# A change to a kernel

A Trainium2 kernel in Tile. Each change is traced through the code before it is run; then its result is given, and at the end why.

## The inputs

From the reference program:

~~~python
D_MODEL = 1024
BATCH = 1
SEQ = 256
DEPTH = 2
CTX_LEN = 256
GRID_W = 64
EPS = 1e-6
HALF = 0.5
D_FF = 2816
N_ADA = 9
CONV_CH = 384
CONV_K = 31
N_HEADS = 8
Q_LORA = 384
KV_LORA = 256
QK_NOPE = 64
QK_ROPE = 32
V_DIM = 64
ROPE_AXIS = QK_ROPE // 2
ROPE_BASE = 10000.0
ATTN_SCALE = (QK_NOPE + QK_ROPE) ** -0.5
Q_BLOCK = 128
FOURIER_GROUPS = 4
FOURIER_GROUP_CH = 128
FOURIER_WIDTH = FOURIER_GROUPS * FOURIER_GROUP_CH
MIX_WIDTH = 2 * CONV_CH + Q_LORA + KV_LORA + QK_ROPE + FOURIER_WIDTH
N_BRANCH = 3
kernel_name = 'hybrid_conv_mla_fourier_dit_block'
~~~

The reference program's inputs, by name, type and shape:

~~~text
x: float32 [1, 256, 1024]
c: float32 [1, 1024]
ctx: float32 [1, 256, 1024]
c_ctx: float32 [1024]
w_ada: float32 [2, 1024, 9216]
b_ada: float32 [2, 9216]
g_ffn1: float32 [2, 1024]
w1_ffn1: float32 [2, 1024, 2816]
w3_ffn1: float32 [2, 1024, 2816]
w2_ffn1: float32 [2, 2816, 1024]
g_mix: float32 [2, 1024]
w_in: float32 [2, 1024, 1952]
w_dw: float32 [2, 31, 384]
b_dw: float32 [2, 384]
ln_g_conv: float32 [2, 384]
ln_b_conv: float32 [2, 384]
w_pw_conv: float32 [2, 384, 1024]
b_pw_conv: float32 [2, 1024]
g_qnorm: float32 [2, 384]
w_uq: float32 [2, 384, 768]
g_kvnorm: float32 [2, 256]
w_ukv: float32 [2, 256, 1024]
w_o_mla: float32 [2, 512, 1024]
w_fourier: float32 [2, 512, 1024]
b_fourier: float32 [2, 1024]
w_bgate: float32 [2, 1024, 3072]
b_bgate: float32 [2, 3072]
w_out: float32 [2, 1024, 1024]
g_ffn2: float32 [2, 1024]
w1_ffn2: float32 [2, 1024, 2816]
w3_ffn2: float32 [2, 1024, 2816]
w2_ffn2: float32 [2, 2816, 1024]
g_final: float32 [1024]
~~~

## The kernel

This version passes the check below. Parts that the changes do not touch are left out, as marked.

~~~python
from contextlib import ExitStack
import numpy as np
import concourse.bass as bass
import concourse.tile as tile
from concourse import mybir
from concourse.masks import make_identity
F32 = mybir.dt.float32
F32R = mybir.dt.float32r
AF = mybir.ActivationFunctionType
ALU = mybir.AluOpType
PSUM = bass.MemoryType.PSUM
P = 128
D = 1024
KD = D // P
S = 256
T = 2 * S
DEPTH = 2
DFF = 2816
MF = DFF // P
MH = MF // 2
NH = 8
NOPE = 64
ROPE = 32
QKD = NOPE + ROPE
VD = 64
CONV_CH = 384
CONV_K = 31
Q_LORA = 384
KV_LORA = 256
FG = 4
FW = 512
EPS = 1e-6
SCALE = QKD ** -0.5
LAT, CTX = 0, 1
BLK = 8
_ROT = np.array([a * 16 + (1 - b) * 8 + c for a in range(2) for b in range(2) for c in range(8)])
_O_CONV, _O_CQ = 0, 2 * CONV_CH
_O_CKV = _O_CQ + Q_LORA
_O_KR = _O_CKV + KV_LORA
_O_F = _O_KR + ROPE
Z_ORDER = ["a0", "t0", "a1", "t1", "a2", "t2", "ckv0", "ckv1", "kr", "cq0", "cq1", "cq2"]
def _vec_layout():
    at, n = {}, 0
    for name, w in [
        ("g_ffn1", 8), ("g_mix", 8), ("g_ffn2", 8), ("b_ada", 72), ("b_dw", 3), ("w_dw", 93),
        ("ln_g", 3), ("ln_b", 3), ("b_pw", 8), ("g_q", 3), ("g_kv", 2), ("b_four", 8), ("b_bg", 24),
    ]:
        at[name] = (n, w)
        n += w
    return at, n
VEC, NVEC = _vec_layout()
def _blocks_of(w, cols=None):
    k, m = w.shape
    return w.reshape(k // P, P, m // P, P).transpose(2, 0, 1, 3)
def _pack_layer(i, l):
    seq = {}
    def put(name, blocks):
        b = np.asarray(blocks).reshape(-1, P, P)
        out = []
        for g in range(0, len(b), BLK):
            part = b[g : g + BLK]
            out.append(part.transpose(1, 0, 2).reshape(P, -1))
        seq[name] = out
    for f in ("ffn1", "ffn2"):
# ... lines 65 to 103 left out
def _pack_ada(i, l):
    w = i["w_ada"][l].reshape(D, 9, KD, P)
    return np.ascontiguousarray(w.transpose(1, 2, 3, 0)[2 if l == 0 else 0 :])
def _pack_ada_first(i):
    w = i["w_ada"][0].reshape(4, 2, P, 9, 4, 2, P)[:, :, :, :2]
    return np.ascontiguousarray(w.transpose(4, 0, 2, 1, 5, 3, 6)).reshape(4, 4, P, D)
def _cols(v):
    return v.reshape(-1, P).T
def _pack_vecs(i, l):
    out = np.zeros((P, NVEC), np.float32)
    def put(name, a):
        at, w = VEC[name]
        out[:, at : at + w] = a
    for k, n in [("g_ffn1", "g_ffn1"), ("g_mix", "g_mix"), ("g_ffn2", "g_ffn2"), ("b_ada", "b_ada"), ("b_dw", "b_dw"),
                 ("ln_g", "ln_g_conv"), ("ln_b", "ln_b_conv"), ("b_pw", "b_pw_conv"), ("g_q", "g_qnorm"),
                 ("g_kv", "g_kvnorm"), ("b_four", "b_fourier"), ("b_bg", "b_bgate")]:
        put(k, _cols(i[n][l]))
    w = i["w_dw"][l].reshape(CONV_K, 3, P).transpose(2, 1, 0).reshape(P, 93)
    put("w_dw", w)
    return out
def _constants():
# ... lines 125 to 133 left out
    col = np.tile(np.arange(64, dtype=np.float32), rows)
    inv = (1.0 / (np.float32(10000.0) ** (np.arange(8, dtype=np.float32) * np.float32(2.0) / np.float32(16.0)))).astype(np.float32)
    ar, ac = row[:, None] * inv, col[:, None] * inv
    a = np.concatenate([ar, ar, ac, ac], axis=1).astype(np.float32)
    sign = np.tile(np.repeat([-1.0, 1.0], 8), 2)
    rope = np.zeros((P, S), np.float32)
    rope[NOPE : NOPE + ROPE] = np.cos(a.astype(np.float64)).T
    rope[NOPE + ROPE :] = (np.sin(a.astype(np.float64)) * sign).T
    rope[:NOPE] = 1.0
    ctx = np.zeros((P, S), np.float32)
    ctx[:QKD] = 1.0
    return four, np.concatenate([rope, ctx], axis=1)
class Kern:
    def __init__(self, ctx, tc, nc, ap, offs):
        self.tc, self.nc, self.ap, self.offs = tc, nc, ap, offs
        pool = lambda name, bufs, **k: ctx.enter_context(tc.tile_pool(name=name, bufs=bufs, **k))
        self.cp = pool("const", 1)
        self.rawp = pool("raw", 3)
        self.whp = pool("wh", 5)
        self.wlp = pool("wl", 5)
        self.bp = pool("blk", 1)
        self.sp = pool("small", 3)
        self.pmm = pool("pmm", 8, space=PSUM)
        self.n = 0
        self.ahead = {}
        self.later = []
    BUFS = {"hid": 26, "kq": 4, "kt": 4, "tmp": 6, "cv": 3, "sq": 6, "ptmp": 2}
    def blk(self, tag, shape=(P, T), dt=F32, **k):
        self.n += 1
        return self.bp.tile(list(shape), dt, tag=tag, name=f"{tag}_{self.n}", bufs=self.BUFS[tag])
    def pair(self, dt=F32R):
        t = self.blk("kq", (P, 2, T), dt)
        return t[:, 0], t[:, 1]
    def small(self, shape, tag):
        self.n += 1
        return self.sp.tile(list(shape), F32, tag=tag, name=f"{tag}_{self.n}")
    def mm(self):
        self.n += 1
        return self.pmm.tile([P, T], F32, tag="mm", name=f"mm_{self.n}")
    def load(self, l, name, g):
        return self.ahead.pop((l, name, g), None) or self.fetch(l, name, g)
    def prefetch(self, *groups):
        for key in groups:
            self.ahead[key] = self.fetch(*key)
    def fetch(self, l, name, g):
        nc = self.nc
        off, ncol = self.offs[l][name][g]
        self.n += 1
        raw = self.rawp.tile([P, ncol], F32, tag="raw", name=f"raw_{self.n}", padded_shape=[P, 1024])
        src = self.ap[f"w{l}"][off : off + P * ncol].rearrange("(p n) -> p n", p=P)
        nc.sync.dma_start(out=raw, in_=src)
        return self.split_w(raw, ncol)
    def split_w(self, raw, ncol):
        nc = self.nc
        self.n += 1
        wh = self.whp.tile([P, ncol], F32R, tag="wh", name=f"wh_{self.n}", padded_shape=[P, 1024])
        wl = self.wlp.tile([P, ncol], F32R, tag="wl", name=f"wl_{self.n}", padded_shape=[P, 1024])
        a = nc.scalar.copy(out=wh, in_=raw)
        b = nc.vector.tensor_sub(out=wl, in0=raw, in1=wh.bitcast(F32))
        self.split = a.ins, b.ins
        return wh, wl
    def blocks(self, l, name, first=0):
        for g in range(first, len(self.offs[l][name])):
            ncol = self.offs[l][name][g][1]
            wh, wl = self.load(l, name, g)
            for b in range(ncol // P):
                yield wh[:, b * P : (b + 1) * P], wl[:, b * P : (b + 1) * P]
    def acc(self, *sums):
        nc = self.nc
        n = len(sums[0][1])
        for k in range(n):
            for out, terms in sums:
                (lh, ll), (rh, rl) = terms[k]
                nc.tensor.matmul(out, lh, rh, start=k == 0, stop=False)
                nc.tensor.matmul(out, lh, rl, start=False, stop=False)
                nc.tensor.matmul(out, ll, rh, start=False, stop=k == n - 1)
                self.pass_by(3 * rh.shape[-1])
    def after(self, cols, key, f):
        self.later.append([cols, key, f])
    def pass_by(self, cols):
        for e in list(self.later):
            e[0] -= cols
            if e[0] <= 0 and e in self.later:
                self.later.remove(e)
                e[2]()
    def need(self, key):
        while True:
            es = [e for e in self.later if e[1] == key]
            if not es:
                return
            for e in es:
                self.later.remove(e)
                e[2]()
    def split_from(self, src, hi, lo):
        self.nc.scalar.copy(out=hi, in_=src)
        self.nc.vector.tensor_sub(out=lo, in0=src, in1=hi.bitcast(F32))
    def add_square(self, acc, src):
        sq = self.blk("sq", (P, S))
        self.nc.scalar.activation(out=sq, in_=src, func=AF.Square)
        if acc is None:
            return sq
        self.nc.vector.tensor_add(out=acc, in0=acc, in1=sq)
        return acc
    def roots(self, accs, n, d):
        nc, nb = self.nc, n // P
        ps = self.mm()
        for tb in range(nb):
            for i, acc in enumerate(accs):
                nc.tensor.matmul(ps[:, tb : tb + 1], acc[:, tb * P : (tb + 1) * P], self.ones[:, 0:1], start=i == 0, stop=i == len(accs) - 1)
        with self.tc.high_priority():
            ms = self.small([P, 4], "ms")
            nc.vector.tensor_scalar(out=ms[:, :nb], in0=ps[:, :nb], scalar1=1.0 / d, scalar2=EPS, op0=ALU.mult, op1=ALU.add)
            r = self.small([P, 4], "r")
            nc.gpsimd.tensor_tensor(out=r[:, :nb], in0=ms[:, :nb], in1=self.mhalf[:, :nb], op=ALU.pow)
            diag = self.blk("sq", (P, S)) if n == S else self.blk("tmp")
            for tb in range(nb):
                nc.vector.tensor_scalar_mul(diag[:, tb * P : (tb + 1) * P], self.ident, r[:, tb : tb + 1])
        return ps, diag
    def spread(self, ps, diag, n):
        self.nc.tensor.matmul(ps[:, :n], self.ones, diag[:, :n], start=True, stop=True)
        return ps[:, :n]
    def rstd_of(self, accs, d):
        return self.spread(*self.roots(accs, S, d), S)
    def scale_only(self, kb, a, b):
        nc = self.nc
        h, hi, lo = self.h[kb][:, :S], self.uh[kb], self.ul[kb]
        bc = b[:, kb : kb + 1].to_broadcast([P, 2])
        nc.scalar.copy(out=hi[:, S : S + 2], in_=bc)
        nc.vector.tensor_sub(out=lo[:, S : S + 2], in0=bc, in1=hi[:, S : S + 2].bitcast(F32))
        nc.scalar.activation(out=hi[:, :S], in_=h, func=AF.Copy, scale=a[:, kb : kb + 1])
        nc.vector.scalar_tensor_tensor(out=lo[:, :S], in0=h, scalar=a[:, kb : kb + 1], in1=hi[:, :S].bitcast(F32), op0=ALU.mult, op1=ALU.subtract)
    SUMS, ROOTS = 4500, 6500
    def chain(self, key, accs, n, d, use, wait=1):
        def root():
            ps, diag = self.roots(accs, n, d)
            def rest():
                r = self.spread(ps, diag, n)
                with self.tc.high_priority():
                    use(r)
            self.after(wait * self.ROOTS, key, rest)
        self.after(wait * self.SUMS, key, root)
    def norm_mod(self, s, accs, a, b):
        def use(r):
            for kb in range(KD):
                self.modulate(s, kb, r, a, b)
        self.chain(("u", s), accs, S, D, use)
    def modulate(self, s, kb, r, a, b):
        nc = self.nc
        cs = slice(s * S, (s + 1) * S)
        y = self.blk("sq", (P, S))
        nc.vector.scalar_tensor_tensor(out=y, in0=self.h[kb][:, cs], scalar=a[:, kb : kb + 1], in1=r, op0=ALU.mult, op1=ALU.mult)
        hi, lo = self.uh[kb][:, cs], self.ul[kb][:, cs]
        if kb % 3 == 2:
            nc.scalar.activation(out=y, in_=y, func=AF.Identity, bias=b[:, kb : kb + 1])
            nc.scalar.copy(out=hi, in_=y)
            nc.gpsimd.tensor_sub(out=lo, in0=y, in1=hi.bitcast(F32))
        else:
            nc.scalar.activation(out=hi, in_=y, func=AF.Identity, bias=b[:, kb : kb + 1])
            nc.vector.scalar_tensor_tensor(out=lo, in0=y, scalar=b[:, kb : kb + 1], in1=hi.bitcast(F32), op0=ALU.add, op1=ALU.subtract)
    def u(self, kb, cols):
        return self.uh[kb][:, cols], self.ul[kb][:, cols]
    def ada_steps(self, todo):
        nc = self.nc
        cb = []
        for s in (LAT, CTX):
            t = self.blk("kt", (P, D))
            nc.sync.dma_start(out=t, in_=self.ap["crow"][s : s + 1, :].to_broadcast([P, D]))
            cb.append(t)
        for t in cb:
            nc.scalar.activation(out=t, in_=t, func=AF.Silu)
        junk = self.blk("kt", (P, D))
        for l, p in todo:
            m = self.mod[l % 2][p]
            streams = [LAT] if l == DEPTH - 1 and p > 4 else [LAT, CTX]
            for b in range(KD):
                raw = self.blk("kq", (P, D))
                nc.gpsimd.dma_start(out=raw, in_=self.ap[f"ada{l}"][p - (2 if l == 0 else 0), b])
                for s in streams:
                    nc.vector.scalar_tensor_tensor(
                        out=junk, in0=raw, scalar=1.0, in1=cb[s], op0=ALU.mult, op1=ALU.mult, accum_out=m[:, s, b : b + 1]
                    )
                if b < KD - 1:
                    yield
            bv = self.vec(l, "b_ada")[:, p * KD : (p + 1) * KD]
            for s in streams:
                nc.vector.tensor_add(out=m[:, s], in0=m[:, s], in1=bv)
                if p in (1, 4, 7):
                    g = self.vec(l, {1: "g_ffn1", 4: "g_mix", 7: "g_ffn2"}[p])
                    nc.vector.scalar_tensor_tensor(out=m[:, s], in0=m[:, s], scalar=1.0, in1=g, op0=ALU.add, op1=ALU.mult)
                if p in (2, 8):
                    nc.vector.tensor_scalar_mul(m[:, s], m[:, s], 0.5)
            yield
    def start_ada(self, todo):
        self.bg = self.ada_steps(todo)
        self.bg_rate = KD * len(todo) / (2 * MH + 2 * KD - 4)
        self.bg_due = 0.0
    def finish_ada(self):
        for _ in self.bg:
            pass
    def lead_in(self):
        nc = self.nc
        sums = self.blk("tmp")
        nc.scalar.activation(out=sums, in_=self.h[0], func=AF.Square)
        for kb in range(1, KD):
            sq = self.blk("tmp")
            nc.scalar.activation(out=sq, in_=self.h[kb], func=AF.Square)
            nc.vector.tensor_add(out=sums, in0=sums, in1=sq)
        shift, scale = self.mod[0][0], self.mod[0][1]
        bsh = self.vec(0, "b_ada")[:, :KD]
        bsc = self.cp.tile([P, KD], F32, name="bsc")
        nc.vector.tensor_scalar_add(bsc, self.vec(0, "b_ada")[:, KD : 2 * KD], 1.0)
        gain = self.vec(0, "g_ffn1")
        ps = [[self.mm(), self.mm()] for _ in range(2)]
        ws = []
        def product(m, ks):
            for j in range(2):
                wh, wl = ws[m][j]
                for k in ks:
                    c = slice(k * P, (k + 1) * P)
                    for i, (w, x) in enumerate(((wh, self.uh[k]), (wh, self.ul[k]), (wl, self.uh[k]))):
                        nc.tensor.matmul(ps[m][j], w[:, c], x, start=k == 0 and i == 0, stop=k == KD - 1 and i == 2)
        def sums_of(q):
            pa = self.mm()
            for part in range(4):
                raw = self.blk("kq", (P, D))
                nc.sync.dma_start(out=raw, in_=self.ap["ada_first"][q, part])
                for k2 in range(2):
                    kb = 2 * part + k2
                    for j in range(4):
                        c = k2 * 4 * P + j * P
                        nc.tensor.matmul(pa[32 * j : 32 * j + 32, :P], self.cs[:, kb, :], raw[:, c : c + P], start=kb == 0, stop=kb == KD - 1)
            return pa
        def vectors(q, pa):
            row = self.blk("sq", (P, S))
            nc.scalar.copy(out=row[:, :P], in_=pa[:, :P])
            nc.tensor.transpose(pa[:, P : 2 * P], row[:, :P], self.ident)
            for j in range(2):
                kb = 2 * q + j
                c = slice(kb, kb + 1)
                at = P + 64 * j
                nc.vector.tensor_scalar(out=scale[:, :, kb], in0=pa[:, at + 32 : at + 34], scalar1=bsc[:, c], scalar2=gain[:, c], op0=ALU.add, op1=ALU.mult)
                nc.vector.tensor_scalar(out=shift[:, :, kb], in0=pa[:, at : at + 2], scalar1=bsh[:, c], scalar2=None, op0=ALU.add)
            for j in range(2):
                for s in (LAT, CTX):
                    self.modulate(s, 2 * q + j, rs[s], scale[:, s], shift[:, s])
        def weights(m):
            ws.append([self.fetch(0, "ffn1_in", 2 * m + j) for j in range(2)])
        def vectors_after_weights(q, pa):
            a, b = self.split
            with self.tc.issue_after(a), self.tc.issue_after(b):
                vectors(q, pa)
        pa = sums_of(0)
        r = self.spread(*self.roots([sums], T, D), T)
        rs = [r[:, :S], r[:, S:]]
        weights(0)
        vectors_after_weights(0, pa)
        pa = sums_of(1)
        weights(1)
        vectors_after_weights(1, pa)
        product(0, (0, 1))
        product(1, (0, 1))
        vectors(2, sums_of(2))
        product(0, (2, 3))
        pa = sums_of(3)
        product(1, (2, 3))
        vectors(3, pa)
        for ks in ((4, 5), (6, 7)):
            product(0, ks)
            product(1, ks)
        return ps
    def vec(self, l, name):
        at, w = VEC[name]
        return self.vecs[l][:, at : at + w]
    def background(self, n=1):
        self.bg_due += n * self.bg_rate
        while self.bg_due >= 1:
            if self.mark is None:
                next(self.bg, None)
            else:
                with self.tc.issue_after(self.mark.ins):
                    next(self.bg, None)
            self.bg_due -= 1
    def resid(self, ps, kb, s, gate):
        cs = slice(s * S, (s + 1) * S)
        h = self.h[kb]
        self.mark = self.nc.vector.scalar_tensor_tensor(
            out=h[:, cs], in0=ps, scalar=gate[:, s, kb : kb + 1], in1=h[:, cs], op0=ALU.mult, op1=ALU.add
        )
    def out_proj(self, l, name, nk, rhs, streams, gate, norm=None, ahead=(), each=None):
        it = self.blocks(l, name)
        lasts = []
        tail = 0 if norm is None else ((3 if nk == KD else 2) if len(streams) == 2 else 1)
        acc = {s: [None] for s in streams}
        def after(m, s):
            if norm is not None:
                h = self.h[m][:, s * S : (s + 1) * S]
                if m < KD - 1:
                    acc[s][0] = self.add_square(acc[s][0], h)
                elif each is not None or s == CTX:
                    acc[s].append(self.add_square(None, h))
                else:
                    sq = self.blk("sq", (P, S))
                    self.nc.gpsimd.tensor_mul(out=sq, in0=h, in1=h)
                    acc[s].append(sq)
            if each is not None:
                each(m)
        for m in range(KD):
            w = [next(it) for _ in range(nk)]
            if m >= KD - tail:
                lasts.append((m, w))
                continue
            cols = slice(0, S * len(streams))
            ps = self.mm()
            self.acc((ps[:, cols], [(w[k], (rhs[k][0][:, cols], rhs[k][1][:, cols])) for k in range(nk)]))
            for s in streams:
# ... lines 449 to 454 left out
        for s in streams:
            cols = slice(s * S, (s + 1) * S)
            for m, w in lasts:
                ps = self.mm()
                self.acc((ps[:, :S], [(w[k], (rhs[k][0][:, cols], rhs[k][1][:, cols])) for k in range(nk)]))
                with self.tc.high_priority():
# ... lines 461 to 464 left out
    def ffn(self, l, f, streams, norm, ahead, lead=None, r=None, each=None):
# ... lines 466 to 469 left out
        for half in range(2):
            g = []
            def part(w, hid, cols, side_by_side):
                n = cols.stop - cols.start
                p1, p3 = self.mm(), self.mm()
                if r is not None:
                    n, cols = n + 2, slice(cols.start, cols.stop + 2)
                pair = [(p[:, :n], [(w[k][j], self.u(k, cols)) for k in range(KD)]) for j, p in enumerate((p1, p3))]
                if side_by_side:
# ... lines 479 to 482 left out
                if r is not None:
                    self.need("r")
                (gate_of if r is None else gate_late)(p1, p3, hid, cols)
            def gate_late(p1, p3, hid, cols):
                t, t3, b = self.blk("tmp", (P, S)), self.blk("sq", (P, S)), self.small([P, 4], "ms")
                nc.vector.tensor_tensor(out=t, in0=p1[:, :S], in1=r, op=ALU.mult)
                for j, p in enumerate((p1, p3)):
                    nc.vector.tensor_copy(out=b[:, j : j + 1], in_=p[:, S : S + 1])
                nc.scalar.activation(out=t, in_=t, func=AF.Silu, bias=b[:, 0:1])
                nc.vector.tensor_tensor(out=t3, in0=p3[:, :S], in1=r, op=ALU.mult)
                nc.vector.scalar_tensor_tensor(out=t, in0=t3, scalar=b[:, 1:2], in1=t, op0=ALU.add, op1=ALU.mult)
                self.split_from(t, hid[0][:, :S], hid[1][:, :S])
            def gate_of(p1, p3, hid, cols):
                n = cols.stop - cols.start
                t = self.blk("tmp", (P, n))
                nc.scalar.activation(out=t, in_=p1[:, :n], func=AF.Silu)
                self.mark = nc.vector.tensor_tensor(out=t, in0=p3[:, :n], in1=t, op=ALU.mult)
                self.split_from(t, hid[0][:, cols], hid[1][:, cols])
            m = 0
            for p1, p3 in lead or ():
                g.append((self.blk("hid", dt=F32R), self.blk("hid", dt=F32R)))
                gate_of(p1, p3, g[m], slice(0, nt))
                m += 1
            lead = None
            while m < MH:
                n = 2 if len(streams) == 2 and half == 0 and m == 0 else 1
                ws = []
                for _ in range(n):
                    w1 = [next(it) for _ in range(KD)]
                    w3 = [next(it) for _ in range(KD)]
                    ws.append(list(zip(w1, w3)))
                    g.append((self.blk("hid", dt=F32R), self.blk("hid", dt=F32R)))
                for i, cols in enumerate([slice(s * S, (s + 1) * S) for s in streams] if n == 2 else [slice(0, nt)]):
                    for s in streams[i : i + 1] if n == 2 else streams:
                        self.need(("u", s))
                    for j in range(n):
                        part(ws[j], g[m + j], cols, m == 0 and j == 0 and half == 0)
                m += n
                self.background(n)
            self.out_proj(l, f"{f}_out{half}", MH, g, streams, gate, norm if half else None, ahead if half else (), each if half else None)
    def zproj(self, l, name, cols):
        w = list(self.blocks(l, "z_" + name))
        ps = self.mm()
        n = cols.stop - cols.start
        self.acc((ps[:, :n], [(w[k], self.u(k, cols)) for k in range(KD)]))
        return ps[:, :n]
    def conv_steps(self, l, v, acc, ns):
# ... lines 530 to 532 left out
        mid = CONV_K // 2
        grid = lambda t: t[:, : ns * S].rearrange("p (s t) -> p s t", s=ns)
        order = [mid] + [k for k in range(CONV_K) if k != mid]
        def tap(j, k, helper):
# ... lines 537 to 542 left out
            elif helper:
                tmp = grid(self.blk("ptmp"))[:, :, lo:hi]
                nc.gpsimd.tensor_scalar(out=tmp, in0=src, scalar1=c, scalar2=self.zero, op0=ALU.mult, op1=ALU.add)
                nc.gpsimd.tensor_add(out=dst, in0=dst, in1=tmp)
            else:
                nc.vector.scalar_tensor_tensor(out=dst, in0=src, scalar=c, in1=dst, op0=ALU.mult, op1=ALU.add)
        def steps(blocks, helper):
            for k in order:
                for j in blocks:
                    tap(j, k, helper)
                    yield
        return steps((0, 1), False), steps((2,), True)
    def conv_norm(self, l, acc, ns, out):
        nc, n = self.nc, ns * S
        cols = slice(0, n)
        out += [(self.blk("hid", dt=F32R), self.blk("hid", dt=F32R)) for _ in range(3)]
        lg, lb = self.vec(l, "ln_g"), self.vec(l, "ln_b")
        tot = self.blk("tmp")
        nc.vector.tensor_add(out=tot[:, cols], in0=acc[0][:, cols], in1=acc[1][:, cols])
        nc.vector.tensor_add(out=tot[:, cols], in0=tot[:, cols], in1=acc[2][:, cols])
        def use(r):
            for j in range(3):
                y = acc[j][:, cols]
                nc.vector.tensor_tensor(out=y, in0=y, in1=r, op=ALU.mult)
                nc.scalar.activation(out=y, in_=y, func=AF.Silu, scale=lg[:, j : j + 1], bias=lb[:, j : j + 1])
                self.split_from(y, out[j][0][:, cols], out[j][1][:, cols])
        def centre():
            ps = self.mm()
            nc.tensor.matmul(ps[:, cols], self.ones, tot[:, cols], start=True, stop=True)
            with self.tc.high_priority():
                sums = self.blk("tmp")
                for j in range(3):
                    nc.vector.scalar_tensor_tensor(
                        out=acc[j][:, cols], in0=ps[:, cols], scalar=-1.0 / CONV_CH, in1=acc[j][:, cols], op0=ALU.mult, op1=ALU.add
                    )
                    if j == 0:
                        nc.scalar.activation(out=sums[:, cols], in_=acc[j][:, cols], func=AF.Square)
                        continue
                    sq = self.blk("tmp")
                    nc.scalar.activation(out=sq[:, cols], in_=acc[j][:, cols], func=AF.Square)
                    nc.vector.tensor_add(out=sums[:, cols], in0=sums[:, cols], in1=sq[:, cols])
            self.chain("conv", [sums], n, CONV_CH, use, wait=1.5)
        self.after(self.SUMS, "conv", centre)
    def lora_norm(self, l, z, gname, n, key):
        nc = self.nc
        out = [(self.blk("hid", dt=F32R), self.blk("hid", dt=F32R)) for _ in z]
        def use(r):
            for j, b in enumerate(z):
                g = self.vec(l, gname)[:, j : j + 1]
                nc.vector.scalar_tensor_tensor(out=b[:, :n], in0=b[:, :n], scalar=g, in1=r, op0=ALU.mult, op1=ALU.mult)
                self.split_from(b[:, :n], out[j][0][:, :n], out[j][1][:, :n])
        with self.tc.high_priority():
            acc = self.blk("tmp")
            nc.scalar.activation(out=acc[:, :n], in_=z[0][:, :n], func=AF.Square)
            for b in z[1:]:
                sq = self.blk("tmp")
                nc.scalar.activation(out=sq[:, :n], in_=b[:, :n], func=AF.Square)
                nc.vector.tensor_add(out=acc[:, :n], in0=acc[:, :n], in1=sq[:, :n])
        self.chain(key, [acc], n, len(z) * P, use, wait=1.8)
        return out
    def rope_keys(self, src):
        nc = self.nc
        lo, hi = slice(NOPE, QKD), slice(QKD, P)
        f = self.blk("tmp")
        nc.scalar.copy(out=f[lo, S:], in_=src[lo, S:])
        t = self.blk("sq", (P, S))
        nc.vector.tensor_tensor(out=f[lo, :S], in0=src[lo, :S], in1=self.rope[lo, :S], op=ALU.mult)
        nc.vector.tensor_tensor(out=t[lo, :], in0=src[hi, :S], in1=self.rope[hi, :S], op=ALU.mult)
        nc.vector.tensor_add(out=f[lo, :S], in0=f[lo, :S], in1=t[lo, :])
        kt = []
        for _ in range(4):
            t = self.blk("kt", (P, 2, T), F32R)
            kt.append((t[:, 0], t[:, 1]))
        kr = kt[0]
        for rows in (lo, hi):
            nc.scalar.copy(out=kr[0][rows], in_=f[lo])
            nc.vector.tensor_sub(out=kr[1][rows], in0=f[lo], in1=kr[0][lo].bitcast(F32))
        for to in kt[1:]:
            for dst, src in zip(to, kr):
                nc.gpsimd.tensor_scalar(
                    out=dst[NOPE:], in0=src[NOPE:].bitcast(F32), scalar1=self.one[NOPE:], scalar2=self.zero[NOPE:], op0=ALU.mult, op1=ALU.add
                )
        return kt
    def scores(self, u):
        nc, nk = self.nc, u["nkb"] * P
        (qh, ql), (kh, kl) = u["q"], u["k"]
        ps = self.mm()
        qc = slice(u["s"] * S + u["qb"] * P, u["s"] * S + (u["qb"] + 1) * P)
        kc = slice(u["key0"], u["key0"] + nk)
        self.acc((ps[:, :nk], [((qh[:, qc], ql[:, qc]), (kh[:, kc], kl[:, kc]))]))
        nb = self.small([P, 1], "nb")
        self.top = nc.vector.reduce_max(out=nb, in_=ps[:, :nk], axis=mybir.AxisListType.X, negate=True)
        p = self.blk("tmp" if nk > S else "sq", (P, nk))
        sm = self.small([P, 1], "sm")
        self.exp = nc.scalar.activation(out=p, in_=ps[:, :nk], func=AF.Exp, bias=nb, accum_out=sm)
# ... lines 638 to 641 left out
    def turn(self, u):
        nkb, qb, p = u["nkb"], u["qb"], u["p"]
        if qb == 0:
            self.n += 1
            pool, tag = (self.whp, "wh") if u["hh"] == 0 else (self.wlp, "wl")
            u["pt"].append(pool.tile([P, 4 * S], F32, tag=tag, name=f"pt{tag}_{self.n}").rearrange("p (k q) -> p k q", q=S))
        pp = self.mm()
        for kb in range(nkb):
            self.nc.tensor.transpose(pp[:, kb * P : (kb + 1) * P], p[:, kb * P : (kb + 1) * P], self.ident)
        src = pp[:, : nkb * P].rearrange("p (k q) -> p k q", q=P)
        self.nc.scalar.copy(out=u["pt"][0][:, :nkb, qb * P : (qb + 1) * P], in_=src)
    def values(self, pair, vals):
        po = self.mm()
        u = pair[0]
        b0, nk = u["key0"] // P, u["nkb"]
        for kb in range(nk):
            for h in pair:
                rows = slice(h["hh"] * VD, (h["hh"] + 1) * VD)
                c = slice(h["pr"] * P + rows.start, h["pr"] * P + rows.stop)
                self.nc.tensor.matmul(po[rows, :S], vals[b0 + kb][:, c], h["pt"][0][:, kb], start=kb == 0, stop=kb == nk - 1)
            self.pass_by(4 * S)
        cs = slice(u["s"] * S, (u["s"] + 1) * S)
        self.split_from(po[:, :S], u["o"][0][:, cs], u["o"][1][:, cs])
    def attention(self, l, last, streams, cols, kvn, cqn, kt, vals, first, fill, ahead, each):
        nc = self.nc
        att, units, done = [], [], {}
        ks, qs, wbs = {}, {}, {}
        def load_pair(pr):
            wbs[pr] = list(self.blocks(l, f"qk{pr}"))
        def keys(pr):
            wb = wbs[pr]
            pk = self.mm()
            self.acc((pk, [(wb[6 + k], kvn[k]) for k in range(2)]))
            for hh in range(2):
                kh, kl = kt[(2 * pr + hh) % 4]
                self.split_from(pk[hh * NOPE : (hh + 1) * NOPE], kh[:NOPE], kl[:NOPE])
                ks[2 * pr + hh] = (kh, kl)
            att.append((self.blk("hid", dt=F32R), self.blk("hid", dt=F32R)))
        def queries(pr, hh):
            wb = wbs[pr]
            pq = self.mm()
            self.acc((pq[:, cols], [(wb[hh * 3 + k], (cqn[k][0][:, cols], cqn[k][1][:, cols])) for k in range(3)]))
            qf = self.blk("tmp")
            nc.vector.tensor_tensor(out=qf[:, cols], in0=pq[:, cols], in1=self.rope[:, cols], op=ALU.mult)
            qh, ql = self.pair()
            self.split_from(qf[:, cols], qh[:, cols], ql[:, cols])
            qs[2 * pr + hh] = (qh, ql)
        for pr in range(NH // 2):
            for hh in range(2):
                for s in streams:
                    pt = []
                    for qb in range(2):
                        units.append({"pr": pr, "hh": hh, "s": s, "qb": qb, "nkb": 4 if s == LAT else 2, "key0": 0 if s == LAT else S, "pt": pt})
        per = len(units) // NH
        load_pair(0)
# ... lines 697 to 701 left out
        for i in range(len(units) + lag + 1):
            if i < len(units):
                u = units[i]
                h = 2 * u["pr"] + u["hh"]
                u["q"], u["k"], u["o"] = qs[h], ks[h], att[u["pr"]]
                self.scores(u)
                each(i)
                at = i % per
                if at == 0 and u["hh"] == 0 and u["pr"] + 1 < NH // 2:
                    load_pair(u["pr"] + 1)
                if u["pr"] + 1 == NH // 2 and u["hh"] == 0 and at == 0:
                    self.prefetch(ahead)
                if at == max(0, per - 4) and u["hh"] == 1 and u["pr"] + 1 < NH // 2:
                    keys(u["pr"] + 1)
                if at == max(0, per - 3) and 0 < h + 1 < NH and h + 1 not in qs:
                    queries((h + 1) // 2, (h + 1) % 2)
            if i >= len(units) and fill:
                fill.pop(0)()
            if 0 <= i - lag < len(units):
                self.turn(units[i - lag])
            j = i - lag - 1
            if 0 <= j < len(units) and units[j]["qb"] == 1:
                u = units[j]
                key = u["pr"], u["s"]
                done.setdefault(key, []).append(u)
                if len(done[key]) == 2:
                    self.values(done[key], vals)
# ... lines 729 to 731 left out
    def mixer(self, l, last, norm, each=None):
        nc = self.nc
        streams = [LAT] if last else [LAT, CTX]
        ns = len(streams)
        cols = slice(0, ns * S)
        full = slice(0, T)
        ckv = list(self.pair(F32))
        cq = list(self.pair(F32)) + [self.blk("tmp")]
        heads = [("ckv0", ckv[0], [LAT, CTX]), ("ckv1", ckv[1], [LAT, CTX]), ("cq0", cq[0], streams)]
        ws = [list(self.blocks(l, "z_" + name)) for name, _, _ in heads]
        for s in (LAT, CTX):
            self.need(("u", s))
            cl = slice(s * S, (s + 1) * S)
            for part in (slice(0, 2), slice(2, 3)):
                todo = [(dst, w) for (_, dst, of), w in zip(heads[part], ws[part]) if s in of]
                if not todo:
                    continue
                ps = [self.mm() for _ in todo]
                self.acc(*[(q[:, :S], [(w[k], self.u(k, cl)) for k in range(KD)]) for q, (_, w) in zip(ps, todo)])
                for q, (dst, _) in zip(ps, todo):
                    nc.scalar.copy(out=dst[:, cl], in_=q[:, :S])
        kvn = self.lora_norm(l, ckv, "g_kv", T, "kv")
        for j in (1, 2):
            ps = self.zproj(l, f"cq{j}", cols)
            nc.scalar.copy(out=cq[j][:, cols], in_=ps)
        cqn = self.lora_norm(l, cq, "g_q", ns * S, "q")
        kt = self.rope_keys(self.zproj(l, "kr", full))
        v = [self.blk("cv") for _ in range(3)]
        for j in range(3):
            pa, pt = self.zproj(l, f"a{j}", cols), self.zproj(l, f"t{j}", cols)
            sg = self.blk("tmp", (P, ns * S))
            gate = nc.scalar.activation(out=sg, in_=pt, func=AF.Sigmoid)
            nc.vector.tensor_tensor(out=v[j][:, cols], in0=pa, in1=sg, op=ALU.mult)
        self.need("kv")
        self.need("q")
        vals = []
        warm = self.small([P, 1], "warm")
        with self.tc.issue_after(gate.ins):
            nc.scalar.activation(out=warm, in_=self.zero, func=AF.Exp)
        def value_rows():
            vw = self.load(l, "v", 0)
            for tb in range(4):
                tc_ = slice(tb * P, (tb + 1) * P)
                ps = self.mm()
                self.acc((ps, [((kvn[k][0][:, tc_], kvn[k][1][:, tc_]), (vw[0][:, k * T : (k + 1) * T], vw[1][:, k * T : (k + 1) * T])) for k in range(2)]))
                vals.append(self.blk("hid"))
                nc.scalar.copy(out=vals[-1], in_=ps)
        nt = 2 * ns
        zt, zs = [], []
        def project(i):
            wh, wl = self.load(l, "z_f", i)
            if i == 0:
                zt.extend(self.mm() for _ in range(nt))
            for tb in range(nt):
                tc_ = slice(tb * P, (tb + 1) * P)
                for j in range(2):
                    k = 2 * i + j
                    c = slice(j * T, (j + 1) * T)
                    for n, (x, w) in enumerate(((self.uh, wh), (self.uh, wl), (self.ul, wh))):
                        nc.tensor.matmul(zt[tb], x[k][:, tc_], w[:, c], start=k == 0 and n == 0, stop=k == KD - 1 and n == 2)
                self.pass_by(6 * T)
                if i == KD // 2 - 1:
                    zs.append((self.blk("hid", dt=F32R), self.blk("hid", dt=F32R)))
                    self.split_from(zt[tb], *zs[tb])
        conv = [self.blk("hid") for _ in range(3)]
        near, far = self.conv_steps(l, v, conv, ns)
        def taps(n, ins):
            with self.tc.issue_after(ins):
                for _ in range(n):
                    next(near, None)
        per_m, at_m = (4, 4) if last else (5, 3)
        def during(i):
            taps(1 if last else i % 4 // 3, self.top.ins)
            if last or i % 2:
                with self.tc.issue_after(self.soft.ins):
                    next(far, None)
        att = self.attention(l, last, streams, cols, kvn, cqn, kt, vals, value_rows, [lambda: project(0), lambda: project(1)], (l, "z_f", 0), during)
        with self.tc.issue_after(self.soft.ins):
            for _ in far:
                pass
        fw = self.const_split(0, 2 * S + 2 * P)
        four = []
        part = lambda c0, n: (fw[0][:, c0 : c0 + n], fw[1][:, c0 : c0 + n])
        batches = [[(g, s) for g in (2 * i, 2 * i + 1) for s in streams] for i in range(2)] if ns == 2 else [[(g, LAT) for g in range(FG)]]
        ev, od = slice(0, P), slice(P, S)
        def over_tokens(batch):
            bh, bl = self.blk("kq", (P, 4, S), F32R), self.blk("kq", (P, 4, S), F32R)
            for i in range(2):
                ps = self.mm()
                for j in range(2):
                    g, s = batch[2 * i + j]
                    gc = slice(g * P, (g + 1) * P)
                    self.acc((ps[:, j * S : (j + 1) * S], [((zs[2 * s + tb][0][:, gc], zs[2 * s + tb][1][:, gc]), part(tb * S, S)) for tb in range(2)]))
                src = ps.rearrange("p (g t) -> p g t", g=2)
                self.split_from(src, bh[:, 2 * i : 2 * i + 2], bl[:, 2 * i : 2 * i + 2])
            return bh, bl
        def over_channels(bh, bl):
            ps = self.mm()
            self.acc((ps.rearrange("p (g t) -> p g t", g=4), [(part(2 * S + P, P), (bh[:, :, od], bl[:, :, od]))]))
            odd = self.blk("tmp", (P, 4, P))
            nc.scalar.copy(out=odd, in_=ps.rearrange("p (g t) -> p g t", g=4))
            for i in range(2):
                two = slice(2 * i, 2 * i + 2)
                ps = self.mm().rearrange("p (h g t) -> p h g t", h=2, g=2)
                even = ps[:, 0]
                self.acc((even, [(part(2 * S, P), (bh[:, two, ev], bl[:, two, ev]))]))
                self.acc((ps[:, 1, :, :2], [(part(2 * S, P), (bh[:, two, P : P + 2], bl[:, two, P : P + 2]))]))
                f = self.blk("tmp", (P, 2, S))
                nc.scalar.copy(out=f[:, :, 0:S:P], in_=ps.rearrange("p h g t -> p g h t")[:, :, :, 0])
                nc.vector.tensor_sub(out=f[:, :, 1:P], in0=even[:, :, 1:], in1=odd[:, two, 1:])
                nc.vector.tensor_add(out=f[:, :, S - 1 : P : -1], in0=even[:, :, 1:], in1=odd[:, two, 1:])
                fh, fl = self.blk("hid", dt=F32R), self.blk("hid", dt=F32R)
                self.split_from(f.rearrange("p g t -> p (g t)"), fh, fl)
                if ns == 2:
                    four.append((fh, fl))
                else:
                    four.extend((fh[:, j * S : (j + 1) * S], fl[:, j * S : (j + 1) * S]) for j in range(2))
        warm = self.small([P, 1], "warm")
        with self.tc.issue_after(self.exp.ins):
            nc.scalar.activation(out=warm, in_=self.zero, func=AF.Sigmoid)
        project(2)
        project(3)
        spectra = [over_tokens(b) for b in batches]
        for x in spectra:
            over_channels(*x)
        macc = [self.blk("hid") for _ in range(KD)]
        bb = self.vec(l, "b_bg")
        def branch(name, gi, src, bias, final=None, step=None):
            it, ig = self.blocks(l, name), self.blocks(l, f"bg{gi}")
            for m in range(KD):
                pg = self.mm()
                self.acc((pg[:, cols], [(next(ig), self.u(k, cols)) for k in range(KD)]))
                gt = self.blk("tmp", (P, ns * S))
                nc.scalar.activation(out=gt, in_=pg[:, cols], func=AF.Sigmoid, bias=bb[:, gi * KD + m : gi * KD + m + 1])
                py = self.mm()
                self.acc((py[:, cols], [(next(it), (x[0][:, cols], x[1][:, cols])) for x in src]))
                dst = macc[m][:, cols] if gi == 2 else gt
# ... lines 869 to 876 left out
                if step is not None:
                    step(m, mark.ins)
        y = []
        def normalise(m, ins):
            if m < at_m:
                taps(per_m, ins)
            elif m == at_m:
                taps(100, ins)
                self.conv_norm(l, conv, ns, y)
        branch("wf", 2, four, self.vec(l, "b_four"), step=lambda m, ins: taps(per_m, ins))
        branch("wo", 1, att, None, step=normalise)
        self.need("conv")
        mg = []
        def fin(m):
            mh, ml = self.pair() if m < 4 else (self.blk("hid", dt=F32R), self.blk("hid", dt=F32R))
            self.split_from(macc[m][:, cols], mh[:, cols], ml[:, cols])
            mg.append((mh, ml))
        branch("pw", 0, y, self.vec(l, "b_pw"), final=fin)
        self.out_proj(l, "out", KD, mg, streams, self.mod[l % 2][5], norm, ((l, "ffn2_in", 0), (l, "ffn2_in", 1)), each)
    def const_split(self, c0, n):
        self.n += 1
        raw = self.rawp.tile([P, n], F32, tag="raw", name=f"raw_{self.n}", padded_shape=[P, 1024])
        self.nc.sync.dma_start(out=raw, in_=self.ap["four"][:, c0 : c0 + n])
        wh, wl = self.split_w(raw, n)
        return wh, wl
    def run(self):
        nc, cp, ap = self.nc, self.cp, self.ap
        csrc = cp.tile([P, KD, 2], F32, name="csrc")
        nc.sync.dma_start(out=csrc, in_=ap["cc"])
        self.h = []
        for kb in range(KD):
            hb = self.bp.tile([P, T], F32, tag=f"h{kb}", name=f"h{kb}", bufs=1)
            nc.sync.dma_start(out=hb, in_=ap["xt"][kb])
            self.h.append(hb)
        self.vecs = [cp.tile([P, NVEC], F32, name=f"vec{l}") for l in range(DEPTH)]
        self.rope = cp.tile([P, T], F32, name="rope")
        gfin = cp.tile([P, KD], F32, name="gfin")
        def tables(l):
            nc.sync.dma_start(out=self.vecs[l], in_=ap[f"vec{l}"])
            at, w = VEC["g_q"]
            nc.vector.tensor_scalar_mul(self.vecs[l][:, at : at + w], self.vecs[l][:, at : at + w], SCALE)
        tables(0)
        self.ident = cp.tile([P, P], F32, name="ident")
        make_identity(nc, self.ident)
        self.ones = cp.tile([P, P], F32, name="ones")
        nc.vector.memset(self.ones, 1.0)
        self.zero = cp.tile([P, 1], F32, name="zero")
        nc.vector.memset(self.zero, 0.0)
        self.one = cp.tile([P, 1], F32, name="one")
        nc.vector.memset(self.one, 1.0)
        self.mhalf = cp.tile([P, 4], F32, name="mhalf")
        nc.vector.memset(self.mhalf, -0.5)
        self.cs = cp.tile([P, KD, 32], F32, name="cs")
        nc.vector.memset(self.cs, 0.0)
        nc.scalar.activation(out=self.cs[:, :, 0:2], in_=csrc, func=AF.Silu)
        self.mod = [[cp.tile([P, 2, KD], F32, name=f"mod{j}_{p}") for p in range(9)] for j in range(2)]
        self.uh = [self.bp.tile([P, T], F32R, tag=f"uh{k}", name=f"uh{k}", bufs=1) for k in range(KD)]
        self.ul = [self.bp.tile([P, T], F32R, tag=f"ul{k}", name=f"ul{k}", bufs=1) for k in range(KD)]
# ... lines 935 to 938 left out
        def norm(l, k):
            a, b = self.mod[l % 2][k + 1], self.mod[l % 2][k]
            return lambda s, acc: self.norm_mod(s, acc, a[:, s], b[:, s])
# ... lines 942 to 956 left out
            def late(s, acc):
                self.chain("r", acc, S, D, lambda q: nc.scalar.copy(out=r, in_=q))
            self.mixer(l, last, late, lambda m: self.scale_only(m, a, b))
            def weigh(m):
                nc.scalar.activation(out=self.h[m][:, S:T], in_=self.h[m][:, :S], func=AF.Copy, scale=gfin[:, m : m + 1])
# ... lines 962 to 970 left out
    arrays, offs = {}, []
# ... lines 972 to 992 left out
def kernel(**inputs):
# ... lines 994 to 996 left out
    arrays, offs = _host_arrays(i)
    nc = bacc.Bacc("TRN2", target_bir_lowering=False, num_devices=1, dynamic_dma_scratch_size=4096)
    ap = {}
    for name, a in arrays.items():
        ap[name] = nc.dram_tensor(f"in_{name}", a.shape, mybir.dt.from_np(a.dtype), kind="ExternalInput").ap()
    ap["out"] = nc.dram_tensor("out_t", (KD, P, S), F32, kind="ExternalOutput").ap()
# ... lines 1003 to 1008 left out
~~~

## The check

Each version is built for the chip and then run in the instruction-level simulator with its race detector on. The run must end, and the outputs must be finite and agree with the reference within bounds. A version can fail by a data race, a semaphore race, a deadlock, NaN or inf, wrong values, a read of memory that it has not written, or a refusal by the build. The simulator fills memory that was never written with NaN and refuses most reads of bytes that still belong to an earlier tile. Tile gives a tile its slot at its first write; tiles of one tag take their slots in the order in which the code first writes them, while other ready work may be reordered; a deadlock over slots is found when the kernel is built.

## Change 1, to the kernel above

~~~diff
--- before.py
+++ after.py
@@ -176,13 +176,15 @@
         for key in groups:
             self.ahead[key] = self.fetch(*key)
     def fetch(self, l, name, g):
+        return self.split_w(self.raw_of(l, name, g), self.offs[l][name][g][1])
+    def raw_of(self, l, name, g):
         nc = self.nc
         off, ncol = self.offs[l][name][g]
         self.n += 1
         raw = self.rawp.tile([P, ncol], F32, tag="raw", name=f"raw_{self.n}", padded_shape=[P, 1024])
         src = self.ap[f"w{l}"][off : off + P * ncol].rearrange("(p n) -> p n", p=P)
         nc.sync.dma_start(out=raw, in_=src)
-        return self.split_w(raw, ncol)
+        return raw
     def split_w(self, raw, ncol):
         nc = self.nc
         self.n += 1
@@ -343,19 +345,18 @@
         bsc = self.cp.tile([P, KD], F32, name="bsc")
         nc.vector.tensor_scalar_add(bsc, self.vec(0, "b_ada")[:, KD : 2 * KD], 1.0)
         gain = self.vec(0, "g_ffn1")
-        ps = [[self.mm(), self.mm()] for _ in range(2)]
+        ps = [[self.mm(), self.mm()] for _ in range(3)]
         ws = []
         def product(m, ks):
             for j in range(2):
-                wh, wl = ws[m][j]
                 for k in ks:
-                    c = slice(k * P, (k + 1) * P)
+                    wh, wl = ws[m][j](k)
                     for i, (w, x) in enumerate(((wh, self.uh[k]), (wh, self.ul[k]), (wl, self.uh[k]))):
-                        nc.tensor.matmul(ps[m][j], w[:, c], x, start=k == 0 and i == 0, stop=k == KD - 1 and i == 2)
+                        nc.tensor.matmul(ps[m][j], w, x, start=k == 0 and i == 0, stop=k == KD - 1 and i == 2)
         def sums_of(q):
             pa = self.mm()
             for part in range(4):
-                raw = self.blk("kq", (P, D))
+                raw = self.blk(("kq", "kt")[part % 2], (P, D))
                 nc.sync.dma_start(out=raw, in_=self.ap["ada_first"][q, part])
                 for k2 in range(2):
                     kb = 2 * part + k2
@@ -377,14 +378,29 @@
                 for s in (LAT, CTX):
                     self.modulate(s, 2 * q + j, rs[s], scale[:, s], shift[:, s])
         def weights(m):
-            ws.append([self.fetch(0, "ffn1_in", 2 * m + j) for j in range(2)])
+            ws.append([])
+            for j in range(2):
+                if m < 2:
+                    wh, wl = self.fetch(0, "ffn1_in", 2 * m + j)
+                    ws[m].append(lambda k, wh=wh, wl=wl: (wh[:, k * P : (k + 1) * P], wl[:, k * P : (k + 1) * P]))
+                else:
+                    raw = self.raw_of(0, "ffn1_in", 2 * m + j)
+                    parts = []
+                    for c in (slice(0, T), slice(T, 2 * T)):
+                        parts.append((self.blk("hid", dt=F32R), self.blk("hid", dt=F32R)))
+                        a = nc.scalar.copy(out=parts[-1][0], in_=raw[:, c])
+                        b = nc.vector.tensor_sub(out=parts[-1][1], in0=raw[:, c], in1=parts[-1][0].bitcast(F32))
+                        self.split = a.ins, b.ins
+                    ws[m].append(lambda k, parts=parts: tuple(x[:, k % 4 * P : (k % 4 + 1) * P] for x in parts[k // 4]))
         def vectors_after_weights(q, pa):
             a, b = self.split
             with self.tc.issue_after(a), self.tc.issue_after(b):
                 vectors(q, pa)
         pa = sums_of(0)
         r = self.spread(*self.roots([sums], T, D), T)
-        rs = [r[:, :S], r[:, S:]]
+        sums = self.blk("tmp")
+        nc.scalar.copy(out=sums, in_=r)
+        rs = [sums[:, :S], sums[:, S:]]
         weights(0)
         vectors_after_weights(0, pa)
         pa = sums_of(1)
@@ -392,14 +408,18 @@
         vectors_after_weights(1, pa)
         product(0, (0, 1))
         product(1, (0, 1))
-        vectors(2, sums_of(2))
+        pa = sums_of(2)
         product(0, (2, 3))
+        weights(2)
+        vectors_after_weights(2, pa)
+        product(1, (2, 3))
         pa = sums_of(3)
-        product(1, (2, 3))
+        product(2, (0, 1))
         vectors(3, pa)
+        product(2, (2, 3))
         for ks in ((4, 5), (6, 7)):
-            product(0, ks)
-            product(1, ks)
+            for m in range(3):
+                product(m, ks)
         return ps
     def vec(self, l, name):
         at, w = VEC[name]
~~~

### Trace

1. The diff, in order.
- `fetch` becomes `split_w(raw_of(...), ncol)`. `raw_of` holds the old DMA lines (tag `raw`, 3 slots).
- `ps` goes from two pairs to three (tag `mm`, 8 PSUM banks).
- `product` obtains each weight block by calling `ws[m][j](k)`.
- `sums_of` alternates its staging tile between `kq` and `kt`, 4 slots each.
- `weights(m)` stores functions. For m = 2 it splits into 8 `hid` tiles (26 slots).
- The rstd row is copied from PSUM into a new `tmp` tile (6 slots), and `rs` points there.
- The tail is reordered, `weights(2)` and `vectors_after_weights(2, pa)` are added, and the products run over three m.

2. `raw_of`. The offset, `ncol`, tile shape and DMA are the old lines. `fetch` passes `self.offs[l][name][g][1]`, which is the same `ncol`. `self.n` advances in the same places, so names stay unique. Ordinary fetches are unchanged.

3. Which weight does `ws[m][j](k)` return? For m < 2 the lambda binds `wh=wh, wl=wl` as defaults, so j = 0 does not see j = 1's tiles. k = 0 gives columns 0:128 and k = 7 gives 896:1024, as before. For m = 2, `parts` is also bound by default. T = 512, so part 0 holds raw columns 0:512 and part 1 holds 512:1024. k = 3 gives part 0, 384:512; k = 4 gives part 1, 0:128; k = 7 gives part 1, 384:512. These are the same blocks. The generator inside `tuple(...)` yields hi then lo, matching `wh, wl`. Groups 4 and 5 are w1 and w3 of m = 2, by the same 2m+j rule that gives groups 0 to 3.

4. Are the new operands legal? These `hid` tiles are F32R [128, 512], 2 KiB per partition, like the gate tiles. ScalarE writes the rounded hi half, and VectorE writes lo from `raw` and the hi `bitcast(F32)`. That is the form of `split_from`. All are SBUF tiles starting at partition 0, so the two VectorE inputs share a quadrant. Matmul takes F32R on both sides, as before.

5. Do `hid` slots suffice? `weights(2)` takes 8, the first `hid` writes in the printed order. The gate tiles then take 2 per m, up to 22 in half 0, making 30 against 26. The 19th gate tile must wait for one release. Each weight tile's last reader is in `product(2, (4, 5))` or `product(2, (6, 7))`, for part 1, and `product(2, (2, 3))` for part 0. All of these are traced before the first gate, and none needs a gate tile. The wait is satisfied by earlier work.

6. `raw` slots. Raws 1 to 4 belong to m = 0, 1 and raws 5 and 6 to m = 2. Raw 5 reuses the slot of raw 2, whose two readers are the split in `weights(0)`. Raw 6 follows raw 3 likewise. The `wh` and `wl` tags still hold four tiles from the lead-in, out of five. The next ordinary fetch gets the fifth, and the one after it waits for the m = 0 weights to finish in `product(0, (6, 7))`, which is earlier.

7. `kq`/`kt` staging. Parts 0 to 3 of each q use kq, kt, kq, kt, each 4 KiB (P × D fp32), equal to the other tiles of both tags (`(P, 2, T)`). Over four q's there are eight `kt` tiles, each released by its eight matmuls. Could `ada_steps` hold too many `kt`? It holds two `cb` and one `junk`, three in all. Its generator body starts only on a `next`, and `lead_in` issues none. Even if three were live, one of four slots would rotate. The DMA writes every column before the matmuls read them.

8. PSUM banks, by first write: pa0 (1), roots bank (2), pa1 (3), the four tiles of `ps[0]`, `ps[1]` (7), pa2 (8). Then pa3 is the ninth and `ps[2]` the tenth and eleventh. pa3 needs one release: pa0's last reader is in `vectors(0)`, traced earlier. `ps[2]` needs two more. The roots bank is now released by `nc.scalar.copy(out=sums, in_=r)`, and pa1 by `vectors(1)`. At `product(2, (0, 1))` live tiles are 4 + pa2 + pa3 + 2 = 8 even if pa2 is unread. Had `rs` stayed in PSUM, this point would have had to wait for pa2 to be read; the copy removes that pressure.

9. Does rebinding `sums` break `roots([sums], ...)`? The argument list was evaluated earlier, and `roots` reads the old tile during its matmuls. The new `sums` is a different tile written whole, [128, 512], from the 512 columns that `spread` wrote. `rs` slices 0:256 and 256:512 are read in `modulate` as `in1`. In the lead-in, `tmp` tiles after this one are none, so its slot cannot starve anything there; its last reader is in `vectors(3)`, before the gates.

10. Order of u against products. `vectors(q)` writes `uh`/`ul` for 2q and 2q+1. `product(0, (2, 3))` and `product(1, (2, 3))` need `vectors(1)`, done. `product(2, (0, 1))` and `(2, 3)` need `vectors(0)`, `vectors(1)`. The (4, 5) loop follows `vectors(2)`, and (6, 7) follows `vectors(3)`. No u block is read before its writer in trace order. Each `ps[m][j]` sees start once at k = 0, i = 0 and stop at k = 7, i = 2, and has its own bank, so `first_mm` clears nothing of a neighbour, as the Trainium skill's PSUM page describes.

11. `issue_after` with `self.split`. In `weights(2)` this is the last ScalarE copy and VectorE subtraction. They depend only on raw 6 and free `hid` slots, not on `vectors(2)`. The NoSync edges from `vectors(2)` point backwards, to a split that does not wait for `vectors(2)`, so no cycle forms. `vectors(3)` carries none, as in the old code.

12. The consumer, `ffn`. `for p1, p3 in lead or ()` runs three times, so m = 3 and `while m < MH` covers 3 to 10. The `m == 0` special cases do not fire. The stream must begin at group 6; the line that makes `it` is left out, so whether it follows the length of `lead` cannot be read.

13. Background. Before `out_proj`, half 0 now has 8 calls of `background` rather than 9. The gate vector p = 2 needs 8 steps before `out_proj`. The rate is 8·len(todo)/34. With todo covering p = 2..8 of layer 0 (7 entries) it is 1.65, giving 13 steps. The todo list itself is in the left-out part of `run`; with five or more entries the margin holds.

14. Weighing. The printed changes close: block indices, eight banks, 26 `hid` slots, and program order of u. The riskiest new access is the first write of `ps[2]`, closed by the copy of `r` into `sums` together with the reads of pa0 and pa1 in `vectors(0)` and `vectors(1)`. The remaining exposure is the unseen starting group in `ffn` and the todo list. The forecast is a pass.

Verdict before the run: it passes the check (chance of passing: 83 in 100).

### Result

The version passed the check.

## Why change 1 passed

A near version deadlocked:

~~~text
DeadlockException: Deadlock detected!
Tile wh_56_437 (needed by I-439, InstTensorCopy from kernel.py::191) is waiting for a slot of tag 'wh' of pool 'wh' (bufs=5); all of that tag's slots are held by wh_26_241, wh_28_247, wh_40_317, wh_42_323, wh_54_431.
Tile kq_124_962 (needed by I-963, InstDMACopy from kernel.py::310) is waiting for a slot of tag 'kq' of pool 'blk' (bufs=4); all of that tag's slots are held by kq_103_812, kq_113_885, kq_114_889, kq_93_739.
Tile raw_94_743 (needed by I-744, InstDMACopy from kernel.py::184) is waiting for a slot of tag 'raw' of pool 'raw' (bufs=3); all of that tag's slots are held by raw_55_435, raw_81_663, raw_83_669.
[cut]
~~~

From that version to this one (the hunks that bear on the fault; 2 others are left out):

~~~diff
--- before.py
+++ after.py
@@ -348,9 +350,8 @@
         def product(m, ks):
             for j in range(2):
-                wh, wl = ws[m][j]
                 for k in ks:
-                    c = slice(k * P, (k + 1) * P)
+                    wh, wl = ws[m][j](k)
                     for i, (w, x) in enumerate(((wh, self.uh[k]), (wh, self.ul[k]), (wl, self.uh[k]))):
-                        nc.tensor.matmul(ps[m][j], w[:, c], x, start=k == 0 and i == 0, stop=k == KD - 1 and i == 2)
+                        nc.tensor.matmul(ps[m][j], w, x, start=k == 0 and i == 0, stop=k == KD - 1 and i == 2)
         def sums_of(q):
             pa = self.mm()
@@ -378,5 +379,18 @@
                     self.modulate(s, 2 * q + j, rs[s], scale[:, s], shift[:, s])
         def weights(m):
-            ws.append([self.fetch(0, "ffn1_in", 2 * m + j) for j in range(2)])
+            ws.append([])
+            for j in range(2):
+                if m < 2:
+                    wh, wl = self.fetch(0, "ffn1_in", 2 * m + j)
+                    ws[m].append(lambda k, wh=wh, wl=wl: (wh[:, k * P : (k + 1) * P], wl[:, k * P : (k + 1) * P]))
+                else:
+                    raw = self.raw_of(0, "ffn1_in", 2 * m + j)
+                    parts = []
+                    for c in (slice(0, T), slice(T, 2 * T)):
+                        parts.append((self.blk("hid", dt=F32R), self.blk("hid", dt=F32R)))
+                        a = nc.scalar.copy(out=parts[-1][0], in_=raw[:, c])
+                        b = nc.vector.tensor_sub(out=parts[-1][1], in0=raw[:, c], in1=parts[-1][0].bitcast(F32))
+                        self.split = a.ins, b.ins
+                    ws[m].append(lambda k, parts=parts: tuple(x[:, k % 4 * P : (k % 4 + 1) * P] for x in parts[k // 4]))
         def vectors_after_weights(q, pa):
             a, b = self.split
~~~

The easiest place to break is the third pair of weights. `wh` and `wl` have 5 slots each, and the m = 0 and m = 1 pairs already hold four of each until `product(0, (6, 7))` and `product(1, (6, 7))`. A third pair fetched normally would need six.

The near version did that with `ws.append([self.fetch(0, "ffn1_in", 2 * m + j) for j in range(2)])`. Its message shows wh_56 waiting for a slot while wh_26, wh_28, wh_40, wh_42 and wh_54 hold all five. These are likely the lead-in's first five weight tiles. The first slot to free would be that of an m = 0 tile, after `product(0, (6, 7))`. That product stands behind `product(0, (4, 5))`, which accumulates into the same `ps[0]` tiles and reads what `vectors(2)` writes. `vectors_after_weights(2, pa)` puts those writes behind `self.split`, the split of wh_56 itself, which closes the cycle. The raw and kq waits are likely knock-on.

Here the branch `if m < 2:` stops `wh` at four. For m = 2 the split writes eight `hid` tiles out of 26 slots, all free at that point, so `self.split` waits only for raw data. The lambdas return the same blocks: k = 4 gives `parts[1]`, columns 0:128, which is raw columns 512:640.

The rule, that all slots of a tag held means a wait, comes from the message and the task's statement on slots.

On a chip. No chip run of this version is shown, and a pass in the simulator leaves that open.

The trace in hindsight. The forecast was right. Steps 6 and 11 decided it: four `wh` tiles out of five, and a split that depends "only on raw 6 and free `hid` slots". Step 5 is false in part: "last reader is in `product(2, (4, 5))` or `product(2, (6, 7))`, for part 1". Part 1 holds k = 4 to 7, so its last reader is in `product(2, (6, 7))` alone; the conclusion stands. Step 14 ranked the PSUM banks of `ps[2]` as the riskiest access, while the near version's run shows the `wh` slots to be the limit. Steps 12 and 13 rested on left-out lines, the starting group in `ffn` and the todo list. The pass settles both as far as the simulator check goes.

To carry over. When a lead-in keeps one more set of weights alive, count the tag's slots against tiles whose last reader comes later. Then check whether an `issue_after` edge puts the producers of that reader's inputs behind the tile that waits for a slot.
